# A change to a kernel

A Trainium2 kernel in Tile. Each change is traced through the code before it is run; then its result is given, and at the end why.

## The inputs

From the reference program:

~~~python
D_MODEL = 1024
BATCH = 1
SEQ = 512
DEPTH = 1
MEM_LEN = 256
CONV_W = 512
CONV_WIDTH = 3
ATT_HEADS = 8
ATT_DH = 64
ATT_W = ATT_HEADS * ATT_DH
MOBA_BLOCK = 256
MOBA_TOPK = 3
Q_CHUNK = 16
MEM_HEADS = 4
MEM_DH = 128
MEM_W = MEM_HEADS * MEM_DH
NUM_BUCKETS = 32
MAX_EXACT = NUM_BUCKETS // 2
MAX_DISTANCE = 1024
D_FF = 2816
FFN_CONV_WIDTH = 3
N_BRANCHES = 3
RMS_EPS = 1e-6
NEG = -1e30
IN_SPLITS = [CONV_W, CONV_W, CONV_W, ATT_W, ATT_W, ATT_W, MEM_W, D_MODEL, D_MODEL, D_MODEL]
IN_COLS = sum(IN_SPLITS)
IN_OFFSETS = list(np.cumsum(IN_SPLITS)[:-1])
HG_HEADS = 4
HG_DK = 128
HG_DV = 128
HG_WIDTH = HG_HEADS * HG_DV
SA_HEADS = 4
SA_DH = 64
SA_WIDTH = SA_HEADS * SA_DH
MEM_DH_2 = 64
MEM_WIDTH = MEM_HEADS * MEM_DH_2
MIX_WIDTH = HG_WIDTH + SA_WIDTH + MEM_WIDTH
IDX_HEADS = 8
IDX_DH = 64
TOPK_MAX = 256
N_MEM = 256
D_FF_2 = -(-8 * D_MODEL // (3 * 256)) * 256
CHUNK = 64
Q_BLOCK = 128
EPS = 1e-6
IN_WIDTH = sum(IN_SIZES)
f32 = jnp.float32
def setup_inputs(seed=0):
    out = dict(first_inputs(seed))
    for name, value in second_inputs(seed + 1).items():
        if name != "x":
            out[name + "_2"] = value
    return out
def setup_inputs(seed=0):
    import zlib
    import numpy as np
    out = dict(_drawn_inputs(seed))
    spreads = {}
    factors = {'g_mem': 7.573,
     'b_gate': 8.0,
     'ffn_conv_b': 5.857,
     'norm_mix_2': 6.531,
     'norm_mem_2': 41.967,
     'norm_ffn_2': 16.492,
     'hg_out_gain_2': 21.643,
     'sa_q_gain_2': 141.559,
     'sa_k_gain_2': 97.483,
     'mem_q_gain_2': 37.76,
     'mem_k_gain_2': 46.289}
    for name, (base, spread) in spreads.items():
        noise = np.random.default_rng([zlib.crc32(name.encode()), seed]).standard_normal(out[name].shape)
        drawn = base * np.exp(spread * noise) if base else spread * noise
        out[name] = __import__('jax').numpy.asarray(drawn.astype(out[name].dtype))
    for name, factor in factors.items():
        out[name] = (out[name] * factor).astype(out[name].dtype)
    return out
~~~

## The kernel

This version passes the check below. Parts that the changes do not touch are left out, as marked.

~~~python
import math
from contextlib import ExitStack
import numpy as np
import concourse.bass as bass
import concourse.tile as tile
from concourse import mybir
F32 = mybir.dt.float32
F32R = mybir.dt.float32r
U32 = mybir.dt.uint32
AF = mybir.ActivationFunctionType
ALU = mybir.AluOpType
AX = mybir.AxisListType
P = 128
S = 512
D = 1024
NT = S // P
KD = D // P
DFF = 2816
NFF = DFF // P
EPS = 1e-6
NEG = -1e30
BIG = 3e38
LEVELS = (16, 8, 4, 2, 1, 0)
V_CONV = 0
V_FCW = V_CONV + 3 * 4
V_FCB = V_FCW + 3 * 2 * NFF
V_BG = V_FCB + 2 * NFF
V_HG = V_BG + 24
V_SQ, V_SK, V_MQ, V_MK = V_HG + 1, V_HG + 2, V_HG + 3, V_HG + 4
NV = V_HG + 5
class Program:
    AHEAD = {"w": 2, "hold": 4, "res": 6}
    def __init__(self, load, split, slots=4, raw=3):
        self.load, self.split, self.slots, self.raw = load, split, slots, raw
        self.loaded, self.got = [], []
        self.jobs, self.bg, self.held, self.on_pool = [], {}, 0, False
    def job(self, fn, tiles=(), kind="w", step=True, prefetch=True):
        self.jobs.append((fn, [(t, kind, self.on_pool) for t in tiles], step, prefetch))
    def ctl(self, fn, prefetch=True):
        self.job(fn, step=False, prefetch=prefetch)
    def start(self, name, gen, rate=1.0):
        def f():
            assert name not in self.bg, name
            self.bg[name] = [gen(), rate, 0.0]
        self.ctl(f)
# ... lines 46 to 52 stand in the diff
            next(self.bg[name][0])
        except StopIteration:
            del self.bg[name]
    def fetch(self, n):
        while len(self.loaded) < min(len(self.flat), len(self.got) + n):
            self.loaded.append(self.load(self.flat[len(self.loaded)][0]))
    def prepare(self):
        self.fetch(1)
        n = len(self.got)
        kind, on_pool = self.flat[n][1:]
        self.got.append(self.split(self.loaded[n], kind == "res", on_pool))
        self.loaded[n] = None
        self.held += kind != "res"
    def run(self):
        self.flat = flat = [t for job in self.jobs for t in job[1]]
        got, first = self.got, 0
        for fn, tiles, step, prefetch in self.jobs:
            end = first + len(tiles)
            ahead = 0
            while prefetch and len(got) < len(flat):
                n, kind = len(got), flat[len(got)][1]
                ahead += n >= end and kind == "hold"
                if ahead > 3:
                    break
                if n >= end and (n >= end + self.AHEAD[kind] or (kind != "res" and self.held >= self.slots)):
                    break
                self.prepare()
                self.fetch(self.raw)
            parts = fn(*got[first:end])
            if parts is not None:
                for _ in parts:
# ... lines 84 to 90 left out
    def tick(self):
        for name in list(self.bg):
            b = self.bg[name]
            b[2] += b[1]
            while name in self.bg and b[2] >= 1.0:
                b[2] -= 1.0
                self.advance(name)
def wait(n):
    for _ in range(n):
        yield
def chain(*gens):
    def f():
        for g in gens:
            yield from g()
    return f
def body(tc, ctx, io):
    nc = tc.nc
    v_, a_, g_, pe = nc.vector, nc.scalar, nc.gpsimd, nc.tensor
    mm = pe.matmul
    pool = lambda name, bufs, **kw: ctx.enter_context(tc.tile_pool(name=name, bufs=bufs, reuse_waits="tile", **kw))
    cst = ctx.enter_context(tc.tile_pool(name="cst", bufs=1))
    rawp, wp, sp, tp, smp = pool("rawp", 3), pool("wp", 8), pool("sp", 36), pool("tp", 6), pool("smp", 24)
# ... lines 113 to 119 left out
    def slot(shape, dt=F32):
        return sp.tile(shape, dt, tag="s", name=nm("s"))
    def tmp():
        return tp.tile([P, 512], F32, tag="t", name=nm("t"))
# ... lines 124 to 126 left out
        return psp.tile([P, 512], F32, tag="ps", name=nm("p"))
# ... lines 128 to 131 left out
    def sub_lo(out, x, hi):
        v_.tensor_tensor(out=out, in0=x, in1=hi.bitcast(F32), op=ALU.subtract)
    def pool_scale(out, x, s=1.0):
        g_.tensor_scalar(out, x, s, 0.0, op0=ALU.mult, op1=ALU.add)
    def load(src):
        raw = rawp.tile([P, 1024], F32, tag="raw", name=nm("r"))[:, :src.shape[-1]]
        nc.sync.dma_start(raw, src)
        return raw
    def split(raw, resident, on_pool):
# ... lines 141 to 147 left out
        (g_ if on_pool else v_).tensor_tensor(out=lo[:, :n], in0=raw, in1=hi[:, :n].bitcast(F32), op=ALU.subtract)
        return hi, lo
    pr = Program(load, split)
# ... lines 151 to 160 left out
    def load_gain(name):
        t = slot([P, D])
        nc.sync.dma_start(t, io[name].to_broadcast([P, D]))
        return t
    def rsqrt_small(n, parts, scale, post=None):
        ms, rs = small(n), small(n)
        if len(parts) == 2:
            g_.tensor_scalar(ms, parts[0], parts[1], EPS, op0=ALU.add, op1=ALU.add)
        else:
            g_.tensor_scalar(ms, parts[0], scale, EPS, op0=ALU.mult, op1=ALU.add)
        g_.tensor_tensor(out=rs, in0=ms, in1=negh[:, :n], op=ALU.pow)
        if post is not None:
            r2 = small(n)
            pool_scale(r2, rs, post)
            rs = r2
        return rs
    def ssq(x, scale):
        acc = small(1)
        a_.activation(tmp(), x, AF.Square, scale=scale, accum_out=acc)
        return acc
    class Act:
        def __init__(self, nk):
            self.h, self.l, self.n = {}, {}, nk // 2
# ... lines 184 to 192 left out
        def put_pairs(self, j, t, ps, gain=None):
# ... lines 194 to 204 left out
            for hi, lo, x in parts:
                if gain is None:
                    sub_lo(lo, x, hi)
                else:
                    v_.scalar_tensor_tensor(lo, x, gain, hi.bitcast(F32), op0=ALU.mult, op1=ALU.subtract)
# ... lines 210 to 212 left out
    class Chunks:
        def __init__(self):
            self.c = {}
        def put(self, k, x, on_pool=False):
            s = slot([P, 2, 512], F32R)
            self.c[k] = s
            if on_pool:
# ... lines 220 to 228 left out
        ps = bank()
# ... lines 230 to 235 left out
    def norm_y(x, sq, gain):
        rs = rsqrt_small(1, sq, 1.0)
        y = slot([P, D])
        for hf in range(2):
            c = slice(hf * 512, hf * 512 + 512)
            v_.scalar_tensor_tensor(y[:, c], x[:, c], rs, gain[:, c], op0=ALU.mult, op1=ALU.mult)
# ... lines 242 to 249 left out
    def gemm_T(w, x, out, nk=KD, cols=(0, 512)):
        hi, lo = w
        c0, c1 = cols
        for k in range(nk):
            s = slice(k * P, (k + 1) * P)
            passes(out[:, c0:c1], hi[:, s], lo[:, s], x.hi(k)[:, c0:c1], x.lo(k)[:, c0:c1], k == 0, k == nk - 1)
            if k % 2 and k < nk - 1:
                yield
    def chunk(src, x, use, **kw):
        def f(w):
            o = bank()
            yield from gemm_T(w, x(), o, **kw)
            use(o)
        pr.job(f, [src])
    def head_chunks(srcs, x, uses, before):
        outs, ws = [], []
        def f(hf, n):
            def g(*w):
                if hf == n == 0:
                    outs.extend(bank() for _ in srcs)
                    ws.extend(w)
                for _ in gemm_T(ws[n], x(), outs[n], cols=(hf * 256, hf * 256 + 256)):
# ... lines 272 to 286 left out
    def gemm_N(srcs, x, use, nt=NT):
        outs = []
        n = len(srcs)
        def f(kp):
            def g(w):
                if kp == 0:
                    outs.extend(bank() for _ in range(nt))
                if kp == n - 1:
                    for t in range(nt):
                        for kk in range(2):
                            tile_pass(outs[t], x(), 2 * kp + kk, t, w, kk, False, kk == 1)
                        use(t, outs[t])
                        if t < nt - 1:
                            yield
                    outs.clear()
                    return
                for kk in range(2):
                    i = 2 * kp + kk
                    for t in range(nt):
                        tile_pass(outs[t], x(), i, t, w, kk, i == 0, False)
                        if (kk * nt + t) % 2 and kk * nt + t < 2 * nt - 1:
                            yield
            return g
        for kp in range(n):
            pr.job(f(kp), [srcs[kp]])
    def gemm_out(src, npair, x, epi0, epi1, res=4, korder=None, late=None, need={}):
        korder = korder or list(range(2 * npair))
        outs, ws = [], []
        def stream(hf, kp, n):
            def g(w):
                if kp == 0:
                    outs.clear()
                    outs.extend(bank() for _ in range(NT))
                if hf == 0 and kp == npair - 1:
                    for t in range(NT):
                        for kk in range(2):
                            tile_pass(outs[t], x(), korder[2 * kp + kk], t, w, kk, False, kk == 1)
# ... lines 324 to 327 left out
                for kk in range(2):
                    i = 2 * kp + kk
                    for t in range(NT):
                        tile_pass(outs[t], x(), korder[i], t, w, kk, i == 0, False)
# ... lines 332 to 334 left out
        for kp in range(npair):
            for name in need.get(kp, ()):
                pr.drain(name)
# ... lines 338 to 340 left out
        def last(t):
            def g(*w):
                if t == 0:
                    ws.extend(w)
                    if res == npair:
                        outs.clear()
                        outs.extend(bank() for _ in range(NT))
                for n, wt in enumerate(ws):
                    for kk in range(2):
                        i = 2 * (npair - res + n) + kk
                        tile_pass(outs[t], x(), korder[i], t, wt, kk, i == 0, i == 2 * npair - 1)
# ... lines 352 to 359 left out
    H = lambda: st["h"]
    gain0 = []
    def load_x(t):
        xs[t] = slot([P, D])
        for c in (slice(0, 512), slice(512, D)):
            nc.sync.dma_start(xs[t][:, c], io["x"][t * P:(t + 1) * P, c])
    def first_norm(t):
        sq = [ssq(xs[t][:, i * 512:i * 512 + 512], 1 / 32) for i in range(2)]
        rs = rsqrt_small(1, sq, 1.0)
        ys[t] = slot([P, D])
        for hf in range(2):
            c = slice(hf * 512, hf * 512 + 512)
            v_.scalar_tensor_tensor(ys[t][:, c], xs[t][:, c], rs, gain0[hf], op0=ALU.mult, op1=ALU.mult)
    def late_T(t):
        norm_T(ys.pop(t), put_h(st["h"], t))
    def begin():
        load_x(0)
        grow, ones = slot([1, D]), cst.tile([1, P], F32, name="ones")
# ... lines 378 to 419 left out
    def toeplitz(hd):
        t = tmp()
# ... lines 422 to 425 left out
    def stack_q(dst, ps, scale=1.0):
        for d, (r, o) in zip(dst, HALVES):
            a_.activation(d[r], ps[r], AF.Copy, scale=scale)
        for d, (r, o) in zip(dst, HALVES):
            v_.scalar_tensor_tensor(d[o], ps[r], scale, d[r].bitcast(F32), op0=ALU.mult, op1=ALU.subtract)
    def stack_k(dst, ps):
# ... lines 432 to 434 left out
        for (dh, dl), (r, o) in zip(dst, HALVES):
            for d in (r, o):
                v_.tensor_tensor(out=dl[d], in0=ps[r], in1=dh[r].bitcast(F32), op=ALU.subtract)
# ... lines 438 to 448 left out
    def tri():
        return [slot([P, 2, 512]) for _ in range(3)]
    def causal_pair(ops, vh, addm, put):
        Pm = tri()
        sums, negm, rec = ([small(4), small(4)] for _ in range(3))
        for i in (3, 2, 1, 0):
# ... lines 455 to 461 left out
            for s in range(2):
                pv = p_view(Pm, s, i)
                v_.tensor_tensor_reduce(out=pv, in0=pss[s][:, :n], in1=addm(s, i), scale=-1.0, scalar=BIG,
                                        op0=ALU.add, op1=ALU.min, accum_out=negm[s][:, i:i + 1])
# ... lines 466 to 487 left out
        ps = bank()
# ... lines 489 to 492 left out
    def mem_heads(heads, scale, put):
        Pms, recs = [], []
        for score, _, _, _ in heads:
            Pm = slot([P, 4, 256])
            sums, mx, nmx, rec = small(4), small(4), small(4), small(4)
            for tt in range(2):
# ... lines 499 to 503 left out
                v_.tensor_scalar(nmx[:, c2], mx[:, c2], -scale, None, op0=ALU.mult)
# ... lines 505 to 527 left out
        ps = bank()
        for j in range(2):
            for (_, v, s0, dv), PT in zip(heads, PTs):
                mm(ps[s0:s0 + dv, :], v(j), PT[:, j, :], start=(j == 0), stop=(j == 1))
        put(ps)
    class MemT:
# ... lines 534 to 536 left out
        def build(self):
            gain = load_gain(self.gname)
            xm, ym = [], []
            for t in range(2):
                x = slot([P, D])
# ... lines 542 to 544 left out
            for t in range(2):
                sq = [ssq(xm[t][:, i * 512:i * 512 + 512], 1 / 32) for i in range(2)]
                ym.append(norm_y(xm[t], sq, gain))
# ... lines 548 to 563 left out
    pr.ctl(begin, prefetch=False)
# ... lines 565 to 575 left out
    def q_chunk(c):
        chunk(io["w_in_qk"][c], H, use_q(c))
    def k_chunk(c):
        chunk(io["w_in_qk"][4 + c], H, use_k(c))
    cvt = {}
    def conv_jobs(c):
        W = io["w_in_conv"]
        def use_cc(ps):
            cvt["c"] = tmp()
            a_.copy(cvt["c"], ps)
        def use_cv(ps):
            u, y = tmp(), tmp()
            v_.tensor_tensor(out=u, in0=ps, in1=cvt.pop("c"), op=ALU.mult)
            a_.activation(y, u, AF.Copy, scale=vcol(V_CONV + 8 + c))
            v_.scalar_tensor_tensor(y[:, 1:], u[:, :511], vcol(V_CONV + 4 + c), y[:, 1:], op0=ALU.mult, op1=ALU.add)
            v_.scalar_tensor_tensor(y[:, 2:], u[:, :510], vcol(V_CONV + c), y[:, 2:], op0=ALU.mult, op1=ALU.add)
            cvt["y"] = y
        def use_cb(ps):
            z = tmp()
            v_.tensor_tensor(out=z, in0=ps, in1=cvt.pop("y"), op=ALU.mult)
            cvx.put(c, z, True)
        return [lambda: chunk(W[4 + c], H, use_cc), lambda: chunk(W[8 + c], H, use_cv), lambda: chunk(W[c], H, use_cb)]
# ... lines 598 to 614 left out
    head_chunks([io["w_in_qk"][i] for i in (0, 4, 1, 5)], H, [use_q(0), use_k(0), use_q(1), use_k(1)],
                {(0, 1): small_consts, (0, 3): lambda: late_T(2), (1, 0): lambda: late_T(3)})
    pr.start("bias", bias_rows)
    gemm_N([io["w_in_v"][j] for j in range(4)], H, use_v)
    pr.drain("bias")
    pr.start("moba", chain(*(moba_pair(c) for c in range(4))), 0.35)
# ... lines 621 to 647 left out
    def gate(br, m, use):
        def f(ps):
            th = tmp()
            a_.activation(th, ps, AF.Tanh, scale=0.5, bias=hbg[:, br * 8 + m:br * 8 + m + 1])
            st["th"] = th
        chunk(io["w_in_gate"][br * 8 + m], H, f)
        x = (cvx, oT, omT)[br]
        chunk(io[("w_conv_out", "w_attn_out", "w_mem_out")[br]][m], lambda: x, use, nk=4)
    def use_a(m):
        def f(ps):
            if m % 2 == 0:
                mg[m // 2] = slot([P, 2, 512])
            v_.scalar_tensor_tensor(mg[m // 2][:, m % 2, :], st.pop("th"), 1.0, ps, op0=ALU.add, op1=ALU.mult)
        return f
    def use_bc(m, last):
        def f(ps):
            z, dst = tmp(), mg[m // 2][:, m % 2, :]
            v_.scalar_tensor_tensor(z, st.pop("th"), 1.0, ps, op0=ALU.add, op1=ALU.mult)
            g_.tensor_tensor(out=dst, in0=dst, in1=z, op=ALU.add)
# ... lines 667 to 678 left out
    pr.start("memT", memT.build)
    for m in range(4, KD):
        gate(0, m, use_a(m))
    pr.drain("memT")
    pr.drain("moba")
    for c in range(4):
        chunk(io["w_in_qm"][c], H, use_qm(c))
    for c in range(4):
        chunk(io["w_mk"][c], lambda: memT, use_mk(c), cols=(0, 256))
    gemm_N([io["w_mv"][j] for j in range(4)], lambda: memT, use_mv, nt=2)
    pr.start("mem", chain(*(mem_head(hd) for hd in range(4))), 0.5)
    for m in range(KD):
        gate(1, m, use_bc(m, False))
    pr.drain("mem")
    for m in range(KD):
        gate(2, m, use_bc(m, True))
    def post_norm(gpost, gpre, half):
        d = {}
        def setup():
            d["sq"] = cst.tile([P, NT], F32, name=nm("sqA"))
            d["hn"] = Act(KD)
        def epi0(t, ps):
# ... lines 701 to 705 left out
            a_.activation(tmp(), ps, AF.Square, scale=half / 32, accum_out=d["sq"][:, t:t + 1])
            v_.tensor_tensor(out=d["f", t // 2][:, t % 2, :], in0=ps, in1=d["post"][:, 0:512], op=ALU.mult)
        def epi1(t, ps):
            sqB = small(1)
            a_.activation(tmp(), ps, AF.Square, scale=half / 32, accum_out=sqB)
            rs = rsqrt_small(1, [d["sq"][:, t:t + 1], sqB], 1.0, post=None if half == 1.0 else half)
            f1 = tmp()
            v_.tensor_tensor(out=f1, in0=ps, in1=d["post"][:, 512:D], op=ALU.mult)
            sq = []
            for hf, f in ((0, d["f", t // 2][:, t % 2, :]), (1, f1)):
                x = xs[t][:, hf * 512:hf * 512 + 512]
                v_.scalar_tensor_tensor(x, f, rs, x, op0=ALU.mult, op1=ALU.add)
                sq.append(ssq(x, 1 / 32))
            ys[t] = norm_y(xs[t], sq, d["pre"])
# ... lines 720 to 724 left out
    def next_head(late, srcs, uses, after=None):
        hooks = {(0, 0): late[1], (0, 2): lambda: late[0](2), (0, 3): lambda: late[0](3)}
        if after is not None:
            hooks[1, 1] = after
        head_chunks(srcs, H, uses, hooks)
# ... lines 730 to 733 left out
    def ffn_conv(c, ps):
        u = tmp()
        a_.activation(u, ps, AF.Identity, scale=vcol(V_FCW + 2 * 2 * NFF + c), bias=vcol(V_FCB + c))
        v_.scalar_tensor_tensor(u[:, 1:], ps[:, :511], vcol(V_FCW + 2 * NFF + c), u[:, 1:], op0=ALU.mult, op1=ALU.add)
        v_.scalar_tensor_tensor(u[:, 2:], ps[:, :510], vcol(V_FCW + c), u[:, 2:], op0=ALU.mult, op1=ALU.add)
# ... lines 739 to 744 left out
    def use_up_g(j):
        def f(ps):
            ug, ua = ffn_conv(NFF + j, ps), ff.pop(j)
            v_.tensor_tensor(out=ua, in0=ua, in1=ug, op=ALU.mult)
            act1.put(j, ua, True)
        return f
    W = io["w_up"]
    next_head((late, swap), [W[0], W[NFF], W[1], W[NFF + 1]], [use_up_a(0), use_up_g(0), use_up_a(1), use_up_g(1)])
    for j in range(2, NFF):
        chunk(W[j], H, use_up_a(j))
        chunk(W[NFF + j], H, use_up_g(j))
    e0, e1, late2, swap2 = post_norm("g_post_ffn", "norm_mix_2", 1.0)
    gemm_out(lambda hf, j: io["w_down"][hf * 11 + j], 11, lambda: act1, e0, e1, late=late2)
    iq, ik, sel_, sa = {}, {}, {}, {}
    iw = cst.tile([P, NT, 8], F32, name="iw")
    def use_iq(c):
        def f(ps):
            iq[c] = slot([P, 2, 512], F32R)
            stack_q([iq[c][:, s, :] for s in range(2)], ps)
        return f
    def use_ikw(ps):
        ik["k"] = slot([P, 2, 512], F32R)
        stack_k([(ik["k"][:, 0, :], ik["k"][:, 1, :])], ps)
        ik["w"] = tmp()
        a_.activation(ik["w"][64:72, :], ps[64:72, :], AF.Copy, scale=8 ** -0.5 * 64 ** -0.5)
    def index_weights():
# ... lines 771 to 781 left out
    def index_scores(i):
        def g():
            n = (i + 1) * P
            sc = sel(i)
            for c in range(4):
                pss = []
                for s in range(2):
                    ps = bank()
                    stacked(ps[:, :n], iq[c][:, s, i * P:(i + 1) * P], ik["k"][:, 0, :n], ik["k"][:, 1, :n])
                    pss.append(ps)
                for s in range(2):
                    rl = tmp()[:, :n]
                    a_.activation(rl, pss[s][:, :n], AF.Relu)
                    w = iw[:, i, 2 * c + s:2 * c + s + 1]
                    if c == 0 and s == 0:
                        v_.tensor_scalar(sc, rl, w, None, op0=ALU.mult)
                    else:
                        v_.scalar_tensor_tensor(sc, rl, w, sc, op0=ALU.mult, op1=ALU.add)
                yield
            v_.tensor_tensor(out=sc[:, i * P:n], in0=sc[:, i * P:n], in1=causal, op=ALU.add)
        return g
    def top_keys(i):
        def g():
            sc = sel(i)
            m8 = small(8)
            for r in range(16):
                v_.max(m8, sc)
                v_.match_replace(sc, m8, sc, -BIG)
                yield
            v_.tensor_scalar(sc, sc, -BIG, NEG, op0=ALU.not_equal, op1=ALU.mult)
        return g
    def sel_done():
        yield from wait(1)
        sa["sel"] = True
# ... lines 816 to 831 stand in the diff
        a_.activation(sqr, ps[:, :n * 64], AF.Square)
        ms = small(n)
        v_.tensor_reduce(ms, sqr.rearrange("p (h d) -> p h d", d=64), axis=AX.X, op=ALU.add)
        return ps, nq, nk, rsqrt_small(n, [ms], 1 / 64)
    def head_scale(ps, nq, nk, rs):
        n = nq + nk
        y = slot([P, D])
        x = ps[:, :n * 64].rearrange("p (h d) -> p h d", d=64)
        if nq:
            v_.tensor_tensor(out=y[:, :nq * 64].rearrange("p (h d) -> p h d", d=64), in0=x[:, :nq, :],
                             in1=rs[:, :nq, None].to_broadcast([P, nq, 64]), op=ALU.mult)
        if nk:
            sh = [P, nk, 2, 64]
            v_.tensor_tensor(out=y[:, nq * 64:(nq + 2 * nk) * 64].rearrange("p (h e d) -> p h e d", e=2, d=64),
                             in0=x[:, nq:, None, :].to_broadcast(sh),
                             in1=rs[:, nq:, None, None].to_broadcast(sh), op=ALU.mult)
        return y
    def stack_qT(dst, y, gain):
        ps = transposes([y[:, i * 64:(i + 1) * 64] for i in range(4)])[:64].rearrange("p (h t) -> p h t", t=P)
        xs2 = [ps[:, 2 * c:2 * c + 2, :] for c in range(2)]
        for d, x in zip(dst, xs2):
            a_.activation(d[:64], x, AF.Copy, scale=gain[:64])
        for d, x in zip(dst, xs2):
            v_.scalar_tensor_tensor(d[64:], x, gain[:64], d[:64].bitcast(F32), op0=ALU.mult, op1=ALU.subtract)
    def stack_kT(dh, dl, y, gain):
        ps = transposes([y[:, i * P:(i + 1) * P] for i in range(4)])
        ps = ps.rearrange("p (h t) -> p h t", t=P)
        xs2 = [ps[:, 2 * c:2 * c + 2, :] for c in range(2)]
        for d, x in zip(dh, xs2):
            a_.activation(d, x, AF.Copy, scale=gain)
        for d, l, x in zip(dh, dl, xs2):
            v_.scalar_tensor_tensor(l, x, gain, d.bitcast(F32), op0=ALU.mult, op1=ALU.subtract)
    def scale_heads(key, t):
        if (key, t) in yq:
            yq[key, t] = head_scale(*yq[key, t])
    memT2 = MemT("mem_2", "norm_mem_2")
    m2 = {}
    yq = {}
    def use_mkv2(t, ps):
        if t == 0:
            m2["v"] = slot([P, 2, 256])
        a_.copy(m2["v"][:, t, :], ps[:, 256:512])
        yq["mk", t] = head_norm(ps, 0, 4)
        scale_heads("mk", t - 2)
    def fin_mkv2():
        m2["kh"], m2["kl"] = Heads(256), Heads(256)
        for t in (0, 1):
            yield
            scale_heads("mk", t)
        yield from wait(2)
        for t in range(2):
            stack_kT(m2["kh"].tile(t), m2["kl"].tile(t), yq.pop(("mk", t)), vcol(V_MK))
            yield
        yield
    class Heads:
        def __init__(self, n=512):
            if n == 256:
                t = slot([P, 4, n], F32R)
                self.s = [t[:, 0:2], t[:, 2:4]]
            else:
                self.s = [slot([P, 2, n], F32R) for _ in range(2)]
        def tile(self, t):
            return [x[:, :, t * P:(t + 1) * P] for x in self.s]
        def head(self, hd):
            return self.s[hd // 2][:, hd % 2, :]
    def use_mqsv(t, ps):
        if t == 0:
            sa["v"] = slot([P, 4, 256])
        a_.copy(sa["v"][:, t, :], ps[:, 256:512])
        yq["mq", t] = head_norm(ps, 4, 0)
        scale_heads("mq", t - 2)
    def fin_mq():
        m2["q"] = Heads()
        for t in (2, 3):
            yield
            scale_heads("mq", t)
        yield
        for t in range(NT):
            stack_qT(m2["q"].tile(t), yq.pop(("mq", t)), gsc[:, 1:2])
            yield
    mixed = Act(KD)
    def mem2_pair(c):
        def g():
            hs = []
            for s in range(2):
                hd = 2 * c + s
                def score(t, o, hd=hd):
                    stacked(o, m2["q"].head(hd)[:, t * P:(t + 1) * P], m2["kh"].head(hd), m2["kl"].head(hd))
# ... lines 920 to 932 stand in the diff
        a_.activation(th, ps, AF.Tanh, scale=0.5)
        v_.scalar_tensor_tensor(out, th, 1.0, ps, op0=ALU.add, op1=ALU.mult)
    def use_hf(c):
        def f(ps):
            if c % 2 == 0:
                hg["z"] = slot([P, 2, 512])
            a_.copy(hg["z"][:, c % 2, :], ps)
        return f
    def use_hq(c):
        def f(ps):
            if c % 2 == 0:
                hg["q"] = slot([P, 2, 512])
            silu2(hg["q"][:, c % 2, :], ps)
        return f
    def gates(j):
        def g():
            m64 = tmp()
            nc.scalar.dma_start(m64, io["c_m64"])
            z, e = hg.pop("z"), slot([P, 2, 512])
            a_.activation(e, z, AF.Abs)
            a_.activation(e, e, AF.Exp, scale=-1.0)
            yield
            a_.activation(e, e, AF.Ln, bias=one)
            yield from wait(2)
            lf, k, b = (slot([P, 2, 512]) for _ in range(3))
            v_.scalar_tensor_tensor(lf, z, 0.0, e, op0=ALU.min, op1=ALU.subtract)
            yield
            v_.scalar_tensor_tensor(e, z, 0.0, e, op0=ALU.max, op1=ALU.add)
            yield
            a_.activation(k, e, AF.Exp, scale=-1.0)
            for i in range(2):
                v_.tensor_tensor_scan(b[:, i, :], m64, lf[:, i, :], 0.0, ALU.mult, ALU.add)
                yield
            for i in range(2):
                g_.tensor_tensor(out=e[:, i, :], in0=b[:, i, :], in1=e[:, i, :], op=ALU.add)
            hg["pair", j] = (b, e, k, hg.pop("q"))
            hgrn_offsets(j)
            yield from wait(2)
            hg["ready", j] = True
        return g
    HB = 3
    def hgrn_setup():
        hg["ATd"] = [slot([P, 2, 4, P]) for _ in range(2)]
        hg["QK"] = [slot([P, 2, 512]) for _ in range(HB)]
        for x in hg["ATd"] + hg["QK"]:
            g_.memset(x, 0.0)
            yield
        hg["o128"] = slot([P, 4, 2, P])
        hg["o256"] = [slot([P, 2, 2, 256]) for _ in range(2)]
    def hgrn_offsets(j):
        tot = hg["pair", j][0].rearrange("p i (c t) -> p i c t", t=64)[:, :, :, 63]
        off = cst.tile([P, 4, 2, 4], F32, name=nm("hoff"))
        G128, G256, F128, F256 = (off[:, x] for x in range(4))
        add = lambda o, x, y: g_.tensor_tensor(out=o, in0=x, in1=y, op=ALU.add)
        g_.memset(off, 0.0)
        pool_scale(G128[:, :, 1::2], tot[:, :, 1::4])
        add(G128[:, :, 0::2], tot[:, :, 0::4], tot[:, :, 1::4])
        pool_scale(G256[:, :, 3:4], tot[:, :, 3:4])
        for x in (2, 1, 0):
            add(G256[:, :, x:x + 1], tot[:, :, x:x + 1], G256[:, :, x + 1:x + 2])
        pool_scale(F128[:, :, 1::2], tot[:, :, 2::4])
        pool_scale(F256[:, :, 1:2], tot[:, :, 4:5])
        for x in (2, 3):
            add(F256[:, :, x:x + 1], F256[:, :, x - 1:x], tot[:, :, 3 + x:4 + x])
        hg["off", j] = (G128, G256, F128, F256)
    def hgrn_operands(hd, m, buf):
        j, i2 = hd // 2, hd % 2
        b, c, k, sq = (x[:, i2, :] for x in hg["pair", j])
        if m == 0:
            return sq, k
# ... lines 1003 to 1006 left out
        bo, ce, so = blk(b)[:, :, 1, :], blk(c)[:, :, 0, :], blk(sq)[:, :, 1, :]
        if m >= 128:
            G = (G128 if m == 128 else G256).rearrange("p (n c) -> p n c", c=m // 64)
            Fo = (F128 if m == 128 else F256).rearrange("p (n c) -> p n c", c=m // 64)
            for x in range(256 // m):
                r4 = lambda y: y[:, x, :].rearrange("p (c t) -> p c t", t=64)
                sh = [P, m // 64, 64]
                g_.tensor_tensor(out=r4(qo), in0=r4(bo), in1=Fo[:, x, :, None].to_broadcast(sh), op=ALU.add)
                g_.tensor_tensor(out=r4(ke), in0=G[:, x, :, None].to_broadcast(sh), in1=r4(ce), op=ALU.subtract)
            a_.activation(qo, qo, AF.Exp)
        else:
# ... lines 1018 to 1020 left out
            else:
                g_.tensor_tensor(out=qo, in0=bo, in1=ref, op=ALU.subtract)
                a_.activation(qo, qo, AF.Exp)
            if m > 1:
                g_.tensor_tensor(out=ke, in0=ref, in1=ce, op=ALU.subtract)
# ... lines 1026 to 1029 left out
        v_.tensor_tensor(out=qo, in0=qo, in1=so, op=ALU.mult)
        return Q, K
    def hgrn_products(hd, m, Q, K):
        j, i2 = hd // 2, hd % 2
        ATd, o128, o256 = hg["ATd"][j], hg["o128"], hg["o256"][j]
        ps = bank()
# ... lines 1036 to 1058 left out
        else:
# ... lines 1060 to 1064 left out
            if m == LEVELS[0]:
                hg["acc"] = tmp()[:, :P].rearrange("p (t c) -> p t c", c=32)
# ... lines 1067 to 1070 left out
                for y in range(4):
                    r = slice(32 * y, 32 * y + 32)
                    pool_scale(ATd[r, i2, :, r], hg["acc"][r])
    def hgrn_levels():
        yield from hgrn_setup()
        todo, n = [], 0
        for hd in range(4):
            while ("ready", hd // 2) not in hg:
                yield
            for m in (256, 128, 64, 32, 16, 8, 4, 2, 1, 0):
                todo.append((hd, m, *hgrn_operands(hd, m, hg["QK"][n % HB])))
                n += m > 0
                if len(todo) == HB:
                    hgrn_products(*todo.pop(0))
                yield
        for x in todo:
            hgrn_products(*x)
            yield
    def use_sqk(t, ps):
        yq["sq", t] = head_norm(ps, 4, 4)
        scale_heads("sq", t - 2)
    def fin_sqk():
        sa["q"], sa["kh"], sa["kl"] = Heads(), Heads(), Heads()
        for t in (2, 3):
            yield
            scale_heads("sq", t)
        yield
        for t in range(NT):
            y = yq.pop(("sq", t))
# ... lines 1100 to 1119 stand in the diff
            hi_[t // 2] = slot([P, 2, 512])
        a_.copy(hi_[t // 2][:, t % 2, :], ps)
    def use_hg(t, ps):
        if t % 2 == 0:
            gS[t // 2] = slot([P, 2, 512])
        silu2(gS[t // 2][:, t % 2, :], ps)
    def sa_pair(c):
        def g():
            while "sel" not in sa:
                yield
            def ops(s):
                return tuple(sa[n].head(2 * c + s) for n in ("q", "kh", "kl"))
# ... lines 1132 to 1141 stand in the diff
            j, i2 = hd // 2, hd % 2
            o = ps[:, hd * P:(hd + 1) * P]
            ops = []
            if t >= 2:
                for s in range(2):
                    ops.append((hg["o256"][j][:, i2, s, (t - 2) * P:(t - 1) * P], s))
            if t % 2 == 1:
                ops.append((hg["o128"][:, hd, t // 2, :], t - 1))
            ops.append((hg["ATd"][j][:, i2, t, :], t))
            for n, (l, s) in enumerate(ops):
                mm(o, l, hi_[s // 2][:, s % 2, hd * P:(hd + 1) * P], start=(n == 0), stop=(n == len(ops) - 1))
        sqr = tmp()
        a_.activation(sqr, ps, AF.Square)
        ms = small(4)
        v_.tensor_reduce(ms, sqr.rearrange("p (h d) -> p h d", d=P), axis=AX.X, op=ALU.add)
        rs = rsqrt_small(4, [ms], 0.25 / P, post=0.25)
        y = slot([P, 512])
        v_.tensor_tensor(out=y.rearrange("p (h d) -> p h d", d=P), in0=ps.rearrange("p (h d) -> p h d", d=P),
                         in1=rs[:, :, None].to_broadcast([P, 4, P]), op=ALU.mult)
        g_.tensor_tensor(out=y, in0=y, in1=gS[t // 2][:, t % 2, :], op=ALU.mult)
        return y
    def hgrn_outT(t, y):
        pt = transposes([y[:, i * P:(i + 1) * P] for i in range(4)])
        mixed.put_pairs(0, t, pt, gain=vcol(V_HG))
    def hgrn_tail():
        y = {}
        for n, t in enumerate((3, 2, 1, 0)):
            y[t] = hgrn_out(t)
            yield
            if n >= 2:
                hgrn_outT(t + 2, y.pop(t + 2))
        yield
# ... lines 1174 to 1182 stand in the diff
            if hf == 0 and t == 0:
                d2["hn"], d2["g"] = Act(KD), load_gain("norm_ffn_2")
                d2["sq"] = cst.tile([P, NT, 2], F32, name="sqs")
            x = xs[t][:, hf * 512:hf * 512 + 512]
            v_.tensor_tensor(out=x, in0=ps, in1=x, op=ALU.add)
            a_.activation(tmp(), x, AF.Square, scale=1 / 32, accum_out=d2["sq"][:, t, hf:hf + 1])
            if hf == 1:
                ys[t] = norm_y(xs[t], [d2["sq"][:, t, 0:1], d2["sq"][:, t, 1:2]], d2["g"])
        return f
    def late3(t):
        norm_T(ys.pop(t), put_h(d2["hn"], t))
    def swap3():
        st["h"] = d2["hn"]
    def reload():
        for i in range(NT):
# ... lines 1198 to 1206 stand in the diff
            ff[j] = tmp()
            a_.activation(ff[j], ps, AF.Silu)
        return f
    def use_f_b(j):
        def f(ps):
            u = ff.pop(j)
            v_.tensor_tensor(out=u, in0=ps, in1=u, op=ALU.mult)
            act2.put(j, u, True)
        return f
    W = io["w_ffn_in_2"]
    next_head((late3, swap3), [W[0], W[NFF], W[1], W[NFF + 1]], [use_f_a(0), use_f_b(0), use_f_a(1), use_f_b(1)])
    for j in range(2, NFF):
        chunk(W[j], H, use_f_a(j))
        chunk(W[NFF + j], H, use_f_b(j))
    def out_epi(hf):
        def f(t, ps):
            c = slice(hf * 512, hf * 512 + 512)
            x = xs[t][:, c]
            v_.tensor_tensor(out=x, in0=ps, in1=x, op=ALU.add)
            nc.scalar.dma_start(io["out"][t * P:(t + 1) * P, c], x)
        return f
    gemm_out(lambda hf, j: io["w_ffn_out_2"][hf * 11 + j], 11, lambda: act2, out_epi(0), out_epi(1))
    pr.run()
def _pack_t(w):
    k, m = w.shape
    return np.ascontiguousarray(w.reshape(k // P, P, m // P, P).transpose(2, 1, 0, 3).reshape(m // P, P, k))
def _pack_n(w, perm=None):
    k, m = w.shape
    a = w.reshape(k // P, P, m // 512, 512)
    if perm is not None:
        a = a[perm]
    a = a.reshape(k // 256, 2, P, m // 512, 512)
    return np.ascontiguousarray(a.transpose(3, 0, 2, 1, 4).reshape(-1, P, 1024))
# ... lines 1240 to 1271 left out
def _layout(inputs):
    a = {k: np.asarray(v) for k, v in inputs.items()}
    io = _constants()
    io["x"] = np.ascontiguousarray(a["x"][0])
    io["mem"] = np.ascontiguousarray(a["mem"][0])
    io["mem_2"] = np.ascontiguousarray(a["mem_2"][0])
    io["rel_bias"] = np.ascontiguousarray(a["rel_bias"])
    for n in ("g_pre_mix", "g_post_mix", "g_pre_ffn", "g_post_ffn", "g_mem", "norm_mix_2", "norm_mem_2", "norm_ffn_2"):
        io[n] = np.ascontiguousarray(a[n].reshape(1, D))
    w = a["w_in"][0]
    io["w_in_conv"] = _pack_t(w[:, 0:1536])
    io["w_in_qk"] = _pack_t(w[:, 1536:2560])
    io["w_in_v"] = _pack_n(w[:, 2560:3072])
    io["w_in_qm"] = _pack_t(w[:, 3072:3584])
    io["w_in_gate"] = _pack_t(w[:, 3584:6656])
    for n in ("w_conv_out", "w_attn_out", "w_mem_out"):
        io[n] = _pack_t(a[n][0])
    io["w_mk"] = _pack_t(a["w_mem_kv"][0][:, :512])
    io["w_mv"] = _pack_n(a["w_mem_kv"][0][:, 512:])
    io["w_out"] = _pack_n(a["w_out"][0])
    io["w_up"] = _pack_t(a["w_up"][0])
    io["w_down"] = _pack_n(a["w_down"][0])
    w = a["w_in_2"][0]
    io["w_hq"] = _pack_t(w[:, 0:512])
    io["w_hf"] = _pack_t(w[:, 512:1024])
    io["w_hi"] = _pack_n(w[:, 1024:1536])
    io["w_hg"] = _pack_n(w[:, 1536:2048])
    io["w_sqk"] = _pack_n(w[:, 2048:2560])
    io["w_mqsv"] = _pack_n(np.concatenate([w[:, 3400:3656], w[:, 2560:2816]], axis=1))
# ... lines 1301 to 1307 stand in the diff
    io["c_vecs"] = np.ascontiguousarray(np.concatenate(
        [_cols(a["conv_mix_w"][0].reshape(-1)), _cols(a["ffn_conv_w"][0].reshape(-1)), _cols(a["ffn_conv_b"][0]),
         _cols(a["b_gate"][0]), a["hg_out_gain_2"][0][:, None], two(a["sa_q_gain_2"]), two(a["sa_k_gain_2"]),
         two(a["mem_q_gain_2"]), two(a["mem_k_gain_2"])], axis=1))
    return io
def kernel(**inputs):
    import concourse.bacc as _bacc
    from concourse.bass_utils import run_bass_kernel_spmd as _run
    arrays = _layout(inputs)
    nc = _bacc.Bacc("TRN2", target_bir_lowering=False, num_devices=1)
    io = {n: nc.dram_tensor(n, a.shape, mybir.dt.from_np(a.dtype), kind="ExternalInput").ap()
          for n, a in arrays.items()}
    io["out"] = nc.dram_tensor("out", (S, D), F32, kind="ExternalOutput").ap()
    with tile.TileContext(nc) as tc:
        with ExitStack() as ctx:
            body(tc, ctx, io)
    r = _run(nc, [arrays], core_ids=[0])
    return r.results[0]["out"].reshape(1, S, D)
~~~

## The check

Each version is built for the chip and then run in the instruction-level simulator with its race detector on. The run must end, and the outputs must be finite and agree with the reference within bounds. A version can fail by a data race, a semaphore race, a deadlock, NaN or inf, wrong values, a read of memory that it has not written, or a refusal by the build. The simulator fills memory that was never written with NaN and refuses most reads of bytes that still belong to an earlier tile. Tile gives a tile its slot at its first write; tiles of one tag take their slots in the order in which the code first writes them, while other ready work may be reordered; a deadlock over slots is found when the kernel is built.

## Change 1, to the kernel above

~~~diff
--- before.py
+++ after.py
@@ -46,7 +46,8 @@
     def drain(self, name):
         def f():
             while name in self.bg:
-                self.advance(name)
+                for other in list(self.bg):
+                    self.advance(other)
         self.ctl(f)
     def advance(self, name):
         try:
@@ -816,16 +817,11 @@
     def sel0():
         v_.tensor_copy(sel(0), causal)
         yield
-    W = io["w_iq"]
     def park():
         xdram = drp.tile([NT, P, D], F32, name="xdram")
         st["xd"] = xdram
         for t in range(NT):
             nc.scalar.dma_start(xdram[t], xs.pop(t))
-    next_head((late2, swap2), [W[c] for c in range(4)], [use_iq(c) for c in range(4)], park)
-    chunk(io["w_ikw"], H, use_ikw)
-    pr.start("idx", chain(sel0, index_weights, index_scores(3), index_scores(2), index_scores(1), top_keys(3), top_keys(2),
-                          top_keys(1), sel_done), 0.6)
     def head_norm(ps, nq, nk):
         n = nq + nk
         sqr = tmp()[:, :n * 64]
@@ -920,13 +916,6 @@
                 hs.append((score, lambda j, hd=hd: m2["v"][:, j, hd * 64:(hd + 1) * 64], 64 * s, 64))
             yield from mem_heads(hs, 1.0, lambda ps: mixed.put(6 + c, ps))
         return g
-    pr.on_pool = True
-    pr.start("memT2", memT2.build)
-    gemm_N([io["w_mqsv"][j] for j in range(4)], H, use_mqsv)
-    pr.drain("memT2")
-    pr.start("fin", fin_mq)
-    gemm_N([io["w_mkv2"][j] for j in range(4)], lambda: memT2, use_mkv2, nt=2)
-    pr.start("mem2", chain(fin_mkv2, mem2_pair(0), mem2_pair(1)), 0.5)
     hg = {}
     def silu2(out, ps):
         th = tmp()
@@ -1100,20 +1089,6 @@
             stack_qT(sa["q"].tile(t), y[:, 0:256], gsc[:, 0:1])
             stack_kT(sa["kh"].tile(t), sa["kl"].tile(t), y[:, 256:768], vcol(V_SK))
             yield
-    for c in (0, 1):
-        chunk(io["w_hf"][c], H, use_hf(c))
-    for c in (0, 1):
-        chunk(io["w_hq"][c], H, use_hq(c))
-    pr.start("gates0", gates(0))
-    pr.start("hgrn", hgrn_levels, 0.6)
-    pr.on_pool = False
-    gemm_N([io["w_sqk"][j] for j in range(4)], H, use_sqk)
-    pr.start("fin", fin_sqk)
-    for c in (2, 3):
-        chunk(io["w_hf"][c], H, use_hf(c))
-    for c in (2, 3):
-        chunk(io["w_hq"][c], H, use_hq(c))
-    pr.start("gates1", gates(1))
     hi_, gS = {}, {}
     def use_hi(t, ps):
         if t % 2 == 0:
@@ -1132,10 +1107,6 @@
             yield from causal_pair(ops, lambda s, j: sa["v"][:, j, (2 * c + s) * 64:(2 * c + s) * 64 + 64],
                                    lambda s, i: sel(i), lambda ps: mixed.put(4 + c, ps))
         return g
-    pr.start("sa0", sa_pair(0), 0.5)
-    pr.start("sa1", sa_pair(1), 0.5)
-    gemm_N([io["w_hi"][j] for j in range(4)], H, use_hi)
-    gemm_N([io["w_hg"][j] for j in range(4)], H, use_hg)
     def hgrn_out(t):
         ps = bank()
         for hd in range(4):
@@ -1174,9 +1145,36 @@
         hgrn_outT(1, y.pop(1))
         yield
         hgrn_outT(0, y.pop(0))
-    pr.drain("mem2")
-    pr.drain("hgrn")
-    pr.start("tail", hgrn_tail, 1.0)
+    def mixing():
+        next_head((late2, swap2), [io[n][c] for n in ("w_hf", "w_hq") for c in (0, 1)],
+                  [use_hf(0), use_hf(1), use_hq(0), use_hq(1)], park)
+        pr.start("gates0", gates(0))
+        pr.start("hgrn", hgrn_levels, 0.6)
+        for c in range(4):
+            chunk(io["w_iq"][c], H, use_iq(c))
+        chunk(io["w_ikw"], H, use_ikw)
+        pr.start("idx", chain(sel0, index_weights, index_scores(3), index_scores(2), index_scores(1), top_keys(3),
+                              top_keys(2), top_keys(1), sel_done), 0.6)
+        gemm_N([io["w_hi"][j] for j in range(4)], H, use_hi)
+        gemm_N([io["w_sqk"][j] for j in range(4)], H, use_sqk)
+        pr.start("fin", fin_sqk)
+        for c in (2, 3):
+            chunk(io["w_hf"][c], H, use_hf(c))
+        for c in (2, 3):
+            chunk(io["w_hq"][c], H, use_hq(c))
+        pr.start("gates1", gates(1))
+        pr.start("memT2", memT2.build)
+        gemm_N([io["w_mqsv"][j] for j in range(4)], H, use_mqsv)
+        pr.start("finm", fin_mq)
+        pr.start("sa0", sa_pair(0), 0.5)
+        pr.start("sa1", sa_pair(1), 0.5)
+        pr.drain("memT2")
+        gemm_N([io["w_mkv2"][j] for j in range(4)], lambda: memT2, use_mkv2, nt=2)
+        pr.start("mem2", chain(fin_mkv2, mem2_pair(0), mem2_pair(1)), 0.5)
+        gemm_N([io["w_hg"][j] for j in range(4)], H, use_hg)
+        pr.drain("hgrn")
+        pr.start("tail", hgrn_tail, 1.0)
+    mixing()
     d2 = {}
     def res_epi(hf):
         def f(t, ps):
@@ -1198,9 +1196,9 @@
             xs[i] = slot([P, D])
             nc.sync.dma_start(xs[i], st["xd"][i])
     pr.ctl(reload)
-    korder = [6, 7, 0, 1, 2, 3, 4, 5]
+    korder = [4, 5, 0, 1, 2, 3, 6, 7]
     gemm_out(lambda hf, j: io["w_out_2"][hf * 4 + j], 4, lambda: mixed, res_epi(0), res_epi(1), korder=korder, late=late3,
-             need={1: ("tail",), 3: ("sa0", "sa1")})
+             need={0: ("sa0", "sa1"), 1: ("tail",), 3: ("mem2",)})
     act2 = Chunks()
     def use_f_a(j):
         def f(ps):
@@ -1301,7 +1299,7 @@
     io["w_iq"] = _pack_t(w[:, 2816:3328])
     io["w_ikw"] = _pack_t(np.concatenate([w[:, 3328:3400], np.zeros((D, 56), np.float32)], axis=1))[0]
     io["w_mkv2"] = _pack_n(a["w_mem_kv_2"][0])
-    io["w_out_2"] = _pack_n(a["w_out_2"][0], perm=[6, 7, 0, 1, 2, 3, 4, 5])
+    io["w_out_2"] = _pack_n(a["w_out_2"][0], perm=[4, 5, 0, 1, 2, 3, 6, 7])
     io["w_ffn_in_2"] = _pack_t(a["w_ffn_in_2"][0])
     io["w_ffn_out_2"] = _pack_n(a["w_ffn_out_2"][0])
     two = lambda v: np.concatenate([v[0], v[0]])[:, None]
~~~

### Trace

1. The hunks, in order.
 - `drain`: each pass now advances every background generator.
 - The `w_iq` head, `w_ikw`, `idx` start, `mqsv`/`mkv2`/`memT2` jobs, `hf`/`hq`/`sqk`/`hi`/`hg` jobs and both `on_pool` writes leave their places.
 - `mixing()` issues them in a new order: `hf`/`hq` 0-1 with `gates0` and `hgrn`, then `iq`, `ikw`, `idx`, `hi`, `sqk`, `hf`/`hq` 2-3 with `gates1`, `memT2`, `mqsv`, `finm`, `sa0`, `sa1`, `mkv2`, `mem2`, `hg`, `tail`.
 - `korder` and the `w_out_2` perm become `[4,5,0,1,2,3,6,7]`, with new `need` drains. Resources touched include tag "s" (36 slots), tag "t" (6) and the PSUM banks.

2. Can the new `drain` fail in Python? `list(self.bg)` is a snapshot, and `advance` deletes only its own name, so no KeyError arises. `sa_pair` spins on `while "sel" not in sa: yield`; draining `sa0` now also advances `idx`, whose `sel_done` sets the flag. The loop ends.

3. Output order: `sa_pair(c)` puts chunks 4 and 5, the tail 0-3, `mem2_pair` 6 and 7. Pair 0 of the new `korder` is (4,5) and drains `sa0`/`sa1`; pair 1 is (0,1) and drains `tail`; pair 3 is (6,7) and drains `mem2`. The packed weight uses the same permutation. Values line up.

4. Names before use. `hg["z"]`, `hg["q"]` come from the head chunks before `gates0`. `use_hf(2)` comes about 50 ticks later, when `gates0` (about ten advances) has popped both. `sa["v"]` is written in `use_mqsv`, before `sa0` starts. `finm` and `fin` have distinct names. `m2["q"]` is made by `finm`, which runs at rate 1 ahead of the slower `mem2`. `park` keeps its hook. `on_pool` stays False, so the low parts go to the vector engine, which is legal.

5. Tag "t": `m64` or `ik["w"]` can be live together with `hg["acc"]`, with one or two transients. That is below 6 on the printed lines.

6. Tag "s" needs a count, because lifetimes now overlap differently. Each slot is 4 KiB, 1024 words per partition. A deadlock requires a first write while 36 tiles still have readers later in the code. Ticks: a `chunk` has yields at k=1,3,5, plus presumably one at its end, so about 4; a four-tile `gemm_N` is about 16; `nt=2` about 8. The tick lines are left out, so these are estimates. With `hgrn` started at T=0: `iq` and `ikw` end at 20, `hi` 36, `sqk` 52, `hf`/`hq` 2-3 at 68, `mqsv` 84, `mkv2` 92, `hg` 108.

7. Early part: `index_scores` takes 12 yields at 0.6, so the `iq` and `ik` slots are free near T=46. `hgrn` finishes its operands of heads 0-1 near T=42 and then waits for ("ready",1). With `HB` 3 it keeps two entries in `todo`; the m=0 entry holds `sq` and `k` of pair 0, two slots.

8. At `gates1`, sixth advance (T about 74):
 - `H`: 8 chunks x 512 x (hi, lo) = 8192 words, 8 slots, all needed by the later `hg` gemm.
 - hgrn: `ATd` 2, `QK` 3, `o128` 1, `o256[0]` 1 = 7; pair 0 holds 2; `hi_` 2.
 - `sa` q, kh, kl: `Heads()` is 2 slots each, 6.
 - `e`, `lf`, `k`, `b`, `q`: 5, as `z` had its last read one advance before.

 The sum is 30, plus `sel`. Its storage is left out; as slots its 128+256+384+512 = 1280 words would take 2. `memT2.build` adds a gain and x/y tiles, at least 3. About 35: tight, possibly fitting.

9. Does the next phase relax that? `lf` is freed after the scans, leaving pair 1 with b, e, k, q = 4. Near T=79-84 `hgrn` resumes: pair 0's two slots go and `o256[1]` comes. `memT2` holds 8 chunks x 256 x 2 = 4096 words, at least 4 slots, until the `mkv2` gemm has read them. `sa["v"]` adds 1 at `use_mqsv(0)` and lives until the sa pairs.

10. `yq["mq", t]`: `scale_heads("mq", t - 2)` writes y for t=0 and t=1 during the last `mqsv` job, each a full `[P, D]` slot. `fin_mq` writes y for t=2 and t=3 on its second and third advances (T about 86-87). Only afterwards does `stack_qT(... yq.pop(("mq", t)) ...)` read any of them, so all four are live together. Meanwhile only the first `mkv2` job is over, and `memT2` is at most slightly released.

11. Sum at y for t=3: `H` 8, hgrn 8, `hi_` 2, `sa` operands 6, pair 1 4, `memT2` 4, `sa["v"]` 1, y 4 = 37 without `sel`, about 39 with it. `m2["q"]` then wants 2 more before the last y is released. The bound is 36.

12. Can any of the 37 be released by work already issued? `H` has a later reader in `gemm_N(... w_hg ...)`. `hi_`, `ATd`, `o128` and `o256` are read in `hgrn_out`. The `sa` operands and `sa["v"]` wait for `sel`; `top_keys` alone takes 48 yields at 0.6, so the sa pairs begin long after T=87. `drain("memT2")` advances `idx` at most a few extra times, not enough. Pair 1 serves heads 2-3, until about T=114. Every release therefore lies behind the blocked write in the order of the code.

13. Does the same count clear the old order? There `mem2` ran before `gates1`, so about 8 + 7 + 2 + 6 + 5 + `sa["v"]` 1 + `mixed` 2 + `sel` 2 = 33, with `hi_` later. It fits, which supports the model. The change moves the memory branch (4 + 4 + 2 slots) and `hi_` (2) onto the peak of the hgrn branch.

14. Weighing: names, permutation and drains hold, and Tile generates the semaphores, so neither a race nor wrong values is indicated. The slot count exceeds 36 by one to three or more. What remains uncertain is the hidden tick spacing and the hidden build steps of `MemT`. The forecast is a slot deadlock found at the build.

Verdict before the run: it deadlocks (chance of passing: 24 in 100).

### Result

The version deadlocked.

~~~text
DeadlockException: Deadlock detected!
Tile r1473_8470 (needed by I-8471, InstDMACopy from kernel.py::139) is waiting for a slot of tag 'raw' of pool 'rawp' (bufs=3); all of that tag's slots are held by r1417_8178, r1436_8258, r1448_8347.
Tile s1469_8453 (needed by I-8454, InstTensorTensor from kernel.py::837) is waiting for a slot of tag 's' of pool 'sp' (bufs=36); all of that tag's slots are held by s1147_6503, s1148_6504, s1149_6505, s1150_6506, s1152_6516, s1153_6517, s1154_6518, s1155_6519, s1206_6904, s1207_6905, s1208_6906, s1209_6907, s1210_6908, s1225_7014, s1226_7015, s1227_7016, s1254_7228, s1266_7380, s1284_7464, s1290_7502, s1368_7895, s1369_7896, s1370_7897, s1371_7898, s1372_7899, s1373_7900, s1393_8074, s1408_8138, s1413_8171, s1414_8172, s1439_8310, s1440_8311, s1442_8319, s1443_8320, s1449_8355, s1464_8436.
If the tiles on a line above must be live at the same time, raise bufs= for their tag or give some of them another tag.
  line 1319, in kernel: with tile.TileContext(nc) as tc:
~~~

## Trying a fix

Steps 10 to 12 found it. The refused `s1469` at line 837 is the query product of `head_scale`, likely `yq["mq", 1]`, with all 36 of tag 's' held; `rawp` waits behind. `mixing()` must finish `hgrn`, then selected attention, before building the memory branch.

~~~diff
--- before.py
+++ after.py
@@ -1164,15 +1164,18 @@
             chunk(io["w_hq"][c], H, use_hq(c))
         pr.start("gates1", gates(1))
-        pr.start("memT2", memT2.build)
+        pr.drain("hgrn")
         gemm_N([io["w_mqsv"][j] for j in range(4)], H, use_mqsv)
         pr.start("finm", fin_mq)
+        gemm_N([io["w_hg"][j] for j in range(4)], H, use_hg)
+        pr.drain("finm")
         pr.start("sa0", sa_pair(0), 0.5)
         pr.start("sa1", sa_pair(1), 0.5)
+        pr.drain("sa0")
+        pr.drain("sa1")
+        pr.start("tail", hgrn_tail, 1.0)
+        pr.start("memT2", memT2.build)
         pr.drain("memT2")
         gemm_N([io["w_mkv2"][j] for j in range(4)], lambda: memT2, use_mkv2, nt=2)
         pr.start("mem2", chain(fin_mkv2, mem2_pair(0), mem2_pair(1)), 0.5)
-        gemm_N([io["w_hg"][j] for j in range(4)], H, use_hg)
-        pr.drain("hgrn")
-        pr.start("tail", hgrn_tail, 1.0)
     mixing()
     d2 = {}
~~~

With `hgrn` drained, about 23 slots remain; `sa["v"]`, four y tiles, `m2["q"]` and `gS` bring at most 32. After `w_hg` releases `H`, the four `tri()` sets of `sa0` and `sa1` need about 32. The memory build then meets about 29, even with the tail running. Risks are hidden slots in `MemT` and `causal_pair`, PSUM banks held in `yq` across the `w_hg` gemm, and an earlier peak at `gates1`. Each seems to leave room. Chance of passing: 77 in 100.

The patched version passed the check.

The run confirms that the patched order builds and gives right values in the simulator; it was not run on a chip. It does not confirm the slot sums of the forecast, which rest partly on left-out lines. The patch cures the fault, but no run tested its moves singly, so it is not shown that `mixing()` must finish both `hgrn` and selected attention before the memory branch. It gives up the overlap of `hgrn` with `mqsv`, of `sa0` and `sa1` with the memory branch, and of `memT2.build` with a gemm.

## Why change 1 failed

The rule, from the check's text and the message: a first write waits for a free slot in the code order of its tag, so some holder must be released by work that does not lie behind that write. Before the change, the `mq` tiles were written ahead of `gates1`, the selected-attention `Heads` and `hi_`, so they did not meet that peak.

On a chip. The build stops while the instructions are being ordered, so no program exists and nothing reaches a chip.

The trace in hindsight. The forecast was right. Steps 9 to 12 decided it: the memory branch and `hi_` fall on the peak of the hgrn branch, and the y tiles of `mq` do not fit. The sums of step 11 add up, though the slots of `sel` and `MemT` rest on left-out lines: 33 standing tiles plus 4 y tiles give 37, and 39 with `sel`. With `sel` at 2 the standing set is 35, so the first y makes 36 and the second likely blocks, earlier than the fourth y at which step 11 counts but by the same cause. The tick counts of step 6 rested on left-out lines. Step 13's total of 33 for the old order is a guess that no message confirms. The patched version passed once `hgrn` and selected attention were finished before `memT2` was built, which agrees with those steps.

To carry over. When jobs and background generators sharing one tag are reordered, add up the live tiles at the new overlap, counting a mostly empty tile as a whole slot. Where a first write then finds every slot held, check that at least one holder is released by work that does not lie behind that write.
